# A change to a kernel

A Trainium2 kernel in raw Bass. Each change is traced through the code before it is run; then its result is given, and at the end why.

## The inputs

From the reference program:

~~~python
D_MODEL = 2048
BATCH = 1
SEQ = 1024
DEPTH = 1
CHUNK = 64
D_MIX = D_MODEL
EPS = 1e-6
A_WIDTH = D_MIX // 4
A_GROUPS = 4
A_GDIM = A_WIDTH // A_GROUPS
A_BLOCK = 128
B_HEAD_DIM = 64
B_HEADS = (D_MIX // 2) // B_HEAD_DIM
B_KV_HEADS = 4
B_GQA = B_HEADS // B_KV_HEADS
B_WIDTH = B_HEADS * B_HEAD_DIM
B_KV_WIDTH = B_KV_HEADS * B_HEAD_DIM
WINDOW = 128
WIN_CHUNKS = WINDOW // CHUNK
BAND = WIN_CHUNKS * CHUNK
C_WIDTH = D_MIX - A_WIDTH - B_WIDTH
POOL_SIZES = (2, 4, 8, 16)
C_GROUPS = 4
C_GDIM = C_WIDTH // C_GROUPS
REL_BUCKETS = 32
REL_MAX_DIST = 128
IN_SIZES = (A_WIDTH, A_WIDTH, A_WIDTH,
            B_WIDTH, B_KV_WIDTH, B_KV_WIDTH, B_WIDTH,
            C_WIDTH, C_WIDTH)
D_IN = A_WIDTH * 3 + B_WIDTH * 2 + B_KV_WIDTH * 2 + C_WIDTH * 2
kernel_name = "hybrid_gmlp_swa_pool_streaming_encoder"
_drawn_inputs = setup_inputs
def setup_inputs(seed: int = 0) -> dict:
    key = jax.random.key(seed)
    ks = jax.random.split(key, 13)
    f32 = jnp.float32
    n = lambda k, shape: jax.random.normal(k, shape, dtype=f32)
    return {
        "x": n(ks[0], (BATCH, SEQ, D_MODEL)),
        "norm_g": 1.0 + 0.1 * n(ks[1], (DEPTH, D_MODEL)),
        "w_in": n(ks[2], (DEPTH, D_MODEL, D_IN)) * D_MODEL ** -0.5,
        "a_ln_g": 1.0 + 0.1 * n(ks[3], (DEPTH, A_WIDTH)),
        "a_ln_b": 0.1 * n(ks[4], (DEPTH, A_WIDTH)),
        "a_w_s": n(ks[5], (DEPTH, A_GROUPS, A_BLOCK, A_BLOCK)) * A_BLOCK ** -0.5,
        "a_b_s": 1.0 + 0.1 * n(ks[6], (DEPTH, A_GROUPS, A_BLOCK)),
        "b_sinks": n(ks[7], (DEPTH, B_HEADS)),
        "rel_bias": 0.5 * n(ks[8], (REL_BUCKETS, B_HEADS)),
        "c_w_pool": n(ks[9], (DEPTH, C_GROUPS, C_GDIM, C_GDIM)) * C_GDIM ** -0.5,
        "c_scale": 1.0 + 0.1 * n(ks[10], (DEPTH, C_WIDTH)),
        "w_out": n(ks[11], (DEPTH, D_MIX, D_MODEL)) * D_MIX ** -0.5,
        "final_g": 1.0 + 0.1 * n(ks[12], (D_MODEL,)),
    }
def setup_inputs(seed=0):
    import zlib
    import numpy as np
    out = dict(_drawn_inputs(seed))
    spreads = {}
    factors = {'a_ln_g': 3.791,
     'a_ln_b': 3.707,
     'a_b_s': 2.991,
     'b_sinks': 33.159,
     'rel_bias': 3.246,
     'c_scale': 2.752}
    for name, (base, spread) in spreads.items():
        noise = np.random.default_rng([zlib.crc32(name.encode()), seed]).standard_normal(out[name].shape)
        drawn = base * np.exp(spread * noise) if base else spread * noise
        out[name] = __import__('jax').numpy.asarray(drawn.astype(out[name].dtype))
    for name, factor in factors.items():
        out[name] = (out[name] * factor).astype(out[name].dtype)
    return out
~~~

## The kernel

This version passes the check below. Parts that the changes do not touch are left out, as marked.

~~~python
import math
from contextlib import ExitStack
import numpy as np
import concourse.bass as bass
from concourse import mybir
ALU = mybir.AluOpType
ACT = mybir.ActivationFunctionType
AX = mybir.AxisListType
F32 = mybir.dt.float32
F32R = mybir.dt.float32r
P = 128
SEQ, D = 1024, 2048
HALVES = 2
HS = SEQ // HALVES
ST = HS // P
KT = D // P
CHUNK = 64
# ... lines 18 to 26 stand in the diff
TOTAL = 2 * GROUPS + 4
N_OUTPUTS = 6
G_LN = G_Q + 4
GW = 2048
# ... lines 31 to 33 left out
T_TILES = 34
M_A, M_C = 8, 12
# ... lines 36 to 41 left out
        return 8 + g - G_UA
    return 16 + (g - G_C) // 2
def is_t(g):
# ... lines 45 to 55 stand in the diff
    end = (G_VA, G_Q, G_OUT + 4, G_OUT + 8, G_OUT + 12, GROUPS)[u]
    if half == 1 and u == N_OUTPUTS - 1:
        last, end = (1, end) if st < 2 else (3, end + 4)
    else:
        last = ST - 1
    if st == last:
        eng.wait_ge(group_done, GROUPS * half + end)
    else:
        eng.wait_ge(bank_done[st], N_OUTPUTS * half + u + 1)
def tile_heads(i):
    return 8 * (i // 4) + i % 4, 8 * (i // 4) + 4 + i % 4
def build(nc, x, x_t, w, norm_g, ln_g, ln_b, w_s, b_s, sinks, rel_bias, one_hot, inv_count, w_pool,
          c_scale, final_g, out):
    table = nc.dram_tensor("rel_table", [CHUNK, HEADS, REL], F32).ap()
    with ExitStack() as ctx:
# ... lines 71 to 74 left out
        def sem(name):
            return ctx.enter_context(nc.semaphore(name))
        op_hi = sb("op_hi", [P, KT, HS], F32R)
        op_lo = sb("op_lo", [P, KT, HS], F32R)
        mix = sb("mix", [P, KT, HS])
        raw = sb("raw", [P, 2, GW])
        w_hi = sb("w_hi", [P, 2, GW], F32R)
        w_lo = sb("w_lo", [P, 2, GW], F32R)
        x_raw = sb("x_raw", [P, 2, HS])
        x_sq = sb("x_sq", [P, 2, HS])
        rstd_row = sb("rstd_row", [P, HS])
        k_hi = sb("k_hi", [P, KV_HEADS, CHUNK + HS], F32R)
        k_lo = sb("k_lo", [P, KV_HEADS, CHUNK + HS], F32R)
# ... lines 88 to 94 left out
        norm_g_sb = sb("norm_g_sb", [P, KT])
        ln_g_sb = sb("ln_g_sb", [P, 512])
        ln_b_sb = sb("ln_b_sb", [P, 512])
        w_s_sb = sb("w_s_sb", [P, 4, P])
        b_s_sb = sb("b_s_sb", [P, 4, P])
        sink_sb = sb("sink_sb", [P, HEADS])
        rel_sb = sb("rel_sb", [REL_BUCKETS, HEADS])
        one_hot_sb = sb("one_hot_sb", [REL_BUCKETS, REL])
        table_sb = sb("table_sb", [HEADS, REL])
        bias = sb("bias", [P, HEADS, P])
        inv_sb = sb("inv_sb", [P, 4, HIST])
        w_pool_sb = sb("w_pool_sb", [P, 4, P])
        c_scale_sb = sb("c_scale_sb", [P, 4])
        final_g_sb = sb("final_g_sb", [P, D])
        ones = sb("ones", [P, P])
# ... lines 110 to 112 left out
        eps_sb = sb("eps_sb", [P, 1])
        root_row = sb("root_row", [P, 4])
        rstd_col = sb("rstd_col", [P, 4])
        root_ln = sb("root_ln", [P, 4])
# ... lines 117 to 124 left out
        ssq = sb("ssq", [P, ST, 4])
        ssq_sum = sb("ssq_sum", [P, ST])
        root_y = sb("root_y", [P, ST])
        rstd_y = sb("rstd_y", [P, ST])
        pre, act = x_raw[:, 0, :], x_sq[:, 0, :]
        k_stage = (q_t, pre)
        residual = [probs, probs_t, q_t, aux]
        T = [psum(f"t_bank{i}") for i in range(2)]
# ... lines 133 to 143 stand in the diff
                                                       sem("x_acc_done"))
# ... lines 145 to 152 stand in the diff
        ln_var, ln_root, ln_done = sem("ln_var"), sem("ln_root"), sem("ln_done")
        q_hi_done, q_lo_done, k_hi_done, k_lo_done = (sem("q_hi_done"), sem("q_lo_done"), sem("k_hi_done"),
                                                      sem("k_lo_done"))
        k_saved = sem("k_saved")
        s_ready, shifted, exp_done, p_ready = sem("s_ready"), sem("shifted"), sem("exp_done"), sem("p_ready")
        pt_ready, pt_evac, o_ready, o_evac = sem("pt_ready"), sem("pt_evac"), sem("o_ready"), sem("o_evac")
        gate_fn, gate_used = sem("gate_fn"), sem("gate_used")
        sgu_ready, pool_in, pool_ready = sem("sgu_ready"), sem("pool_in"), sem("pool_ready")
        res_loaded = [sem(f"res_loaded{i}") for i in range(ST)]
        y_evac, y_scaled, y_inverted, ssq_done, ssq_summed, y_root, y_normed, y_stored = (sem("y_evac"), sem("y_scaled"), sem("y_inverted"), sem("ssq_done"), sem("ssq_summed"), sem("y_root"),
                                                        sem("y_normed"), sem("y_stored"))
# ... lines 164 to 166 left out
        def _(sp):
            def store(sp, half, st):
                if half == 0:
                    sp.wait_ge(y_normed, st + 1)
                else:
                    sp.wait_ge(y_normed, ST + 2 * st + 2)
                    sp.wait_ge(y_scaled, st + 1)
                s0 = HS * half + P * st
# ... lines 175 to 214 stand in the diff
                        sp.wait_ge(table_stored, 16)
                        for q0 in (0, CHUNK):
                            sp.dma_start(bias[q0:q0 + CHUNK, :, :],
                                         bass.AP(table.tensor, 127 - CHUNK, [[HEADS * REL - 1, CHUNK], [REL, HEADS], [1, P]])
                                         ).then_inc(bias_loaded, 16)
                    if G_OUT <= g < GROUPS and g % 4 == 1:
                        c = (g - G_OUT) // 4
                        n = 4 * half + c
                        if c == 0:
                            sp.wait_ge(m_lo_done, KT * (half + 1))
# ... lines 225 to 246 left out
        def _(pool):
            settled = [0]
            def settle(ins):
                settled[0] += 1
                ins.then_inc(pool_settled, 1)
                pool.wait_ge(pool_settled, settled[0])
# ... lines 253 to 264 left out
        def _(sc):
            def square_y(half, c, sts=range(ST)):
                for st in sts:
                    n = ST * (4 * half + c) + st
                    sc.wait_ge(y_evac, n + 1)
                    if n >= 1:
                        sc.wait_ge(ssq_done, n)
                    sc.activation(E[1][:], mix[:, 4 * st + c, :], ACT.Square,
                                  accum_out=ssq[:, st, c:c + 1]).then_inc(ssq_done, 1)
            def root_of_y(half):
# ... lines 275 to 305 stand in the diff
                    sc.activation(rstd_row[:], src, ACT.Square).then_inc(x_sq_done, 1)
                else:
# ... lines 308 to 322 stand in the diff
                if n >= 1:
                    sc.wait_ge(s_ready, 2 * n)
                for a in range(2):
                    rows = slice(64 * a, 64 * a + 64)
                    sc.activation(q_stack[rows, a, :], q_t[rows, 0:HS], ACT.Copy).then_inc(q_hi_done, 1)
            def mix_hi(half, kt):
                if kt < 12:
                    sc.wait_ge(x_read, 3 * half + kt // 4 + 1)
                else:
# ... lines 332 to 342 stand in the diff
                    G = GROUPS * half + g
                    if g == G_VA:
                        sc.wait_ge(v_saved, half + 1)
                        for st in range(ST):
                            wait_output(sc, bank_done, group_done, half, 0, st)
                            sc.activation(v[:, st, :], N[st][:, 0:256], ACT.Copy, scale=rstd_col[:, st:st + 1]
                                          ).then_inc(v_evac, 1)
                    if g == G_Q:
                        if half == 1:
                            sc.wait_ge(y_stored, 16 * ST)
                        for st in range(ST):
                            wait_output(sc, bank_done, group_done, half, 1, st)
                            sc.activation(mix[:, M_A:M_A + 4, P * st:P * st + P],
                                          N[st][:].rearrange("p (j d) -> p j d", j=4), ACT.Gelu,
                                          scale=rstd_col[:, st:st + 1]).then_inc(va_evac, 1)
                    if 2 <= G + 1 < TOTAL:
                        split_hi(G + 1)
# ... lines 360 to 370 stand in the diff
                        sc.activation(root_ln[:], mean_var[:, :, 1], ACT.Sqrt, bias=eps_sb[:]
                                      ).then_inc(ln_root, 1)
                    if g >= 1 and is_gate(g - 1):
                        n = GATES * half + gate_index(g - 1)
                        sc.wait_ge(t_evac, T_TILES * half + t_index(g - 1) + 1)
                        if n >= 1:
                            sc.wait_ge(gate_used, n)
                        if g - 1 < G_UA:
                            sc.activation(act[:, 0:HS], pre[:, 0:HS], ACT.Tanh, scale=0.5).then_inc(gate_fn, 1)
# ... lines 380 to 387 stand in the diff
                    if 0 <= n < PIECES:
                        m = PIECES * half + n
                        sc.wait_ge(pt_ready, m + 1)
                        if m >= 1:
                            sc.wait_ge(o_ready, m)
                        sc.activation(probs_t[:, 0:512], PT_bank[:], ACT.Copy).then_inc(pt_evac, 1)
# ... lines 394 to 402 left out
                    if g == G_OUT:
                        mix_hi(half, KT - 1)
                    if G_OUT + 4 <= g < GROUPS and g % 4 == 0:
                        square_y(half, (g - G_OUT) // 4 - 1)
                    if half == 1 and g == 0:
                        square_y(0, 3)
# ... lines 409 to 420 stand in the diff
            def settle(ins):
# ... lines 422 to 431 stand in the diff
                src = mix[:, kt, :] if half == 0 else x_raw[:, kt % 2, :]
                ve.wait_ge(x_hi_done, KT * half + kt + 1)
                ve.scalar_tensor_tensor(out=op_lo[:, kt, :], in0=src, scalar=norm_g_sb[:, kt:kt + 1],
                                        in1=op_hi[:, kt, :].bitcast(F32), op0=ALU.mult, op1=ALU.subtract
                                        ).then_inc(x_lo_done, 1)
            def mix_lo(half, kt):
                ve.wait_ge(m_hi_done, KT * half + kt + 1)
                ve.tensor_tensor(op_lo[:, kt, :], mix[:, kt, :], op_hi[:, kt, :].bitcast(F32), ALU.subtract
                                 ).then_inc(m_lo_done, 1)
            def take(half, g, dst):
                ve.tensor_tensor(dst, T[t_index(g) % 2][:], rstd_row[:], ALU.mult).then_inc(t_evac, 1)
                ve.wait_ge(t_evac, T_TILES * half + t_index(g) + 1)
            def gate_ready(half, g):
                ve.wait_ge(gate_fn, GATES * half + gate_index(g) + 1)
            def softmax_scores(half, n):
# ... lines 447 to 450 left out
                for c in range(2):
                    rows = slice(64 * c, 64 * c + 64)
                    for a in range(2):
                        last = ve.scalar_tensor_tensor(
# ... lines 455 to 464 left out
                settle(ve.tensor_reduce(row_max[:], scores, AX.X, ALU.max))
                settle(ve.tensor_tensor(row_max[:].rearrange("p (h t) -> p h t", h=2),
                                        row_max[:].rearrange("p (h t) -> p h t", h=2), sink4, ALU.max))
                ve.tensor_tensor(sink_d[:].rearrange("p (h t) -> p h t", h=2), sink4,
                                 row_max[:].rearrange("p (h t) -> p h t", h=2), ALU.subtract
# ... lines 470 to 485 stand in the diff
                    own, other = slice(64 * a, 64 * a + 64), slice(64 - 64 * a, 128 - 64 * a)
                    ve.tensor_tensor(q_stack[other, a, :], q_t[own, 0:HS], q_stack[own, a, :].bitcast(F32),
                                     ALU.subtract).then_inc(q_lo_done, 1)
# ... lines 489 to 504 left out
            def pool_means(half, j):
                window = POOLS[j]
                bufs, src = (probs_t, q_t), probs
                for m in range(j + 1):
                    lo, by, dst = 2 ** (m + 1) - 1, 2 ** m, bufs[m % 2]
# ... lines 510 to 512 left out
                last = ve.scalar_tensor_tensor(out=aux[:, HIST:HIST + HS], in0=src[:, HIST:HIST + HS],
                                               scalar=1.0 / window, in1=probs[:, HIST:HIST + HS],
                                               op0=ALU.mult, op1=ALU.subtract)
                if half == 0:
                    settle(last)
                    settle(ve.tensor_tensor(head_sum[:], src[:, HIST:2 * HIST], inv_sb[:, j, :], ALU.mult))
                    last = ve.tensor_tensor(aux[:, HIST:2 * HIST], head_sum[:], probs[:, HIST:2 * HIST],
                                            ALU.subtract)
                last.then_inc(pool_in, 1)
            def take_y(half, c, sts=range(ST)):
                for st in sts:
                    wait_output(ve, bank_done, group_done, half, 2 + c, st)
                    ve.wait_ge(res_loaded[st], 16 * (4 * half + c + 1))
                    ve.tensor_tensor(mix[:, 4 * st + c, :], N[st][:], residual[st][:, 0:512], ALU.add
                                     ).then_inc(y_evac, 1)
# ... lines 528 to 530 left out
            def norm_y(st):
                if st == 0:
                    ve.wait_ge(y_root, 1)
                    ve.reciprocal(rstd_y[:], root_y[:]).then_inc(y_inverted, 1)
                    ve.wait_ge(y_inverted, 1)
                row = mix[:, 4 * st:4 * st + 4, :].rearrange("p c d -> p (c d)")
                ve.scalar_tensor_tensor(out=row, in0=row, scalar=rstd_y[:, st:st + 1], in1=final_g_sb[:],
                                        op0=ALU.mult, op1=ALU.mult).then_inc(y_normed, 1)
            def weigh_y(c):
                ve.wait_ge(ssq_done, 16 + 4 * c + 4)
# ... lines 541 to 572 stand in the diff
                    if G_OUT + 4 <= g < GROUPS and g % 4 == 0:
                        take_y(half, (g - G_OUT) // 4 - 1)
# ... lines 575 to 583 stand in the diff
                        sum_ssq()
                    if half == 1 and 1 <= g <= ST:
# ... lines 586 to 610 stand in the diff
                        ve.tensor_copy(v_prev[0:64, 1:ST, :], v[64:128, 0:ST - 1, :]).then_inc(v_ready, 1)
                    if g == G_Q:
                        for st in range(ST):
# ... lines 614 to 656 left out
                    if h >= 0 and is_gate(h):
# ... lines 658 to 679 left out
                        else:
                            j = (h - G_C) // 2
                            ve.wait_ge(pool_ready, 4 * half + j + 1)
                            ve.scalar_tensor_tensor(out=mix[:, M_C + j, :], in0=E[1][:],
                                                    scalar=c_scale_sb[:, j:j + 1], in1=act[:, 0:HS],
                                                    op0=ALU.mult, op1=ALU.mult).then_inc(gate_used, 1)
# ... lines 686 to 688 left out
                    if g == G_OUT - 1:
                        for kt in range(KT - 1):
                            mix_lo(half, kt)
                    if g == G_OUT:
                        mix_lo(half, KT - 1)
# ... lines 694 to 700 stand in the diff
                return part[:, slot, at:at + n]
            def three(psum_out, stat, mov, first, last):
# ... lines 703 to 715 stand in the diff
                    mm = three(bank[:], (w_tile(w_hi, G % 2, at, P), w_tile(w_lo, G % 2, at, P)),
# ... lines 717 to 723 stand in the diff
                if n >= 2:
                    pe.wait_ge(t_evac, n - 1)
# ... lines 726 to 738 stand in the diff
                    if k % (len(kts) // 2) == 0:
                        split_ready(G, k // (len(kts) // 2))
                    if g >= G_OUT and g < G_OUT + 4:
                        pe.wait_ge(m_lo_done, KT * half + kt + 1)
                    for st in sts:
                        pos = slice(P * st, P * st + P)
                        if kt == 0:
                            n_free(half, g, st)
                        mm = three(N[st][:, 0:width], (op_hi[:, kt, pos], op_lo[:, kt, pos]),
                                   (w_tile(w_hi, G % 2, width * k, width), w_tile(w_lo, G % 2, width * k, width)),
# ... lines 749 to 754 stand in the diff
                    pe.wait_ge(y_evac, ST * 3 + st + 1)
                if g == G_VA:
                    pe.wait_ge(v_evac, ST * half + st + 1)
# ... lines 758 to 762 left out
            def scores(half, n):
# ... lines 764 to 770 left out
                for a in range(2):
                    for tl in range(2):
                        q0 = P * (2 * tp + tl)
                        for part in (k_hi, k_lo):
                            mm = pe.matmul(S_bank[a][:, WINDOW * tl:WINDOW * tl + WINDOW], q_stack[:, a, q0:q0 + P],
# ... lines 776 to 778 left out
            def transpose(half, n):
# ... lines 780 to 783 left out
                for b in range(4):
                    mm = pe.transpose(PT_bank[:, P * b:P * b + P], probs[:, P * b:P * b + P], ident[:])
                mm.then_inc(pt_ready, 1)
            def values(half, n):
# ... lines 788 to 793 left out
                for tl in range(2):
                    st = 2 * tp + tl
                    for a in range(2):
                        kv = 2 * (i // 4) + a
                        d, at = slice(64 * kv, 64 * kv + 64), (2 * a + tl) * P
                        for c, vals in enumerate((v_prev, v)):
                            mm = pe.matmul(O_bank[64 * a:64 * a + 64, P * tl + 64 * c:P * tl + 64 * c + 64],
                                           vals[:, st, d], probs_t[:, at + 64 * c:at + 64 * c + 64],
                                           start=True, stop=True)
                mm.then_inc(o_ready, 1)
            for half in range(HALVES):
# ... lines 805 to 815 stand in the diff
                        t_tile(half, g)
                    elif g < G_VA:
                        n_group(half, g, 256, range(8 * (g - G_V), 8 * (g - G_V) + 8))
                    elif g < G_Q:
                        n_group(half, g, 512, range(4 * (g - G_VA), 4 * (g - G_VA) + 4))
                    else:
                        k0 = 4 * ((g - G_OUT) % 4)
# ... lines 823 to 836 stand in the diff
                        values(half, g - SLOT_PV)
                    if 0 <= g - SLOT_PT < PIECES:
# ... lines 839 to 841 left out
                    if G_UA <= g < G_GA:
# ... lines 843 to 846 left out
                        for st in range(ST):
                            mm = pe.matmul(E[0][:, P * st:P * st + P], mix[:, M_A + j, P * st:P * st + P],
# ... lines 849 to 867 left out
    def rows(m, at, width):
        part = m[:, at:at + width].reshape(KT, P, width).transpose(1, 0, 2)
        n = GW // width
        return part.reshape(P, KT // n, GW).transpose(1, 0, 2)
    span = lambda a, n: np.arange(a, a + n)
    pair = lambda base, i: np.concatenate([span(base + DH * h, DH) for h in tile_heads(i)])
    parts = [tile(span(2560 + P * p, P)) for p in range(2)]
# ... lines 875 to 885 left out
    return np.ascontiguousarray(np.concatenate(parts, axis=0))
# ... lines 887 to 889 left out
    (x, norm_g, w_in, a_ln_g, a_ln_b, a_w_s, a_b_s, b_sinks, rel_bias, c_w_pool, c_scale, w_out, final_g) = (
        np.asarray(a) for a in (x, norm_g, w_in, a_ln_g, a_ln_b, a_w_s, a_b_s, b_sinks, rel_bias, c_w_pool,
                                c_scale, w_out, final_g))
    heads = np.array([h for i in range(8) for h in tile_heads(i)])
    one_hot = (t5_bucket(np.arange(REL) - 127)[None, :] == np.arange(REL_BUCKETS)[:, None]).astype(np.float32)
# ... lines 895 to 919 left out
~~~

## The check

Each version is built for the chip and then run in the instruction-level simulator with its race detector on. The run must end, and the outputs must be finite and agree with the reference within bounds. A version can fail by a data race, a semaphore race, a deadlock, NaN or inf, wrong values, a read of memory that it has not written, or a refusal by the build. The simulator fills memory that was never written with NaN and refuses most reads of bytes that still belong to an earlier tile. The race detector takes semaphore waits and drains, with what follows from them, as order. Queue order serves between TensorE's matmuls and transposes, except in the row-tile case below; on another engine it does not order a compute instruction's write after an earlier compute instruction's read, whatever the distance. It also counts as data races, when nothing orders them, two engines on one PSUM bank and 32-partition quadrant, reads included; two matmuls from different row tiles of one tiling mode into one bank and quadrant; and two Pool instructions in which different Q7 cores both read or both write the same 16 partitions, the cores being counted from each operand's start partition. A wait on an engine's compute instruction covers its earlier compute instructions. Most reads of SBUF or PSUM bytes last written under another tensor's name are refused, padding included.

## Change 1, to the kernel above

~~~diff
--- before.py
+++ after.py
@@ -18,9 +18,11 @@
 HEADS, KV_HEADS, DH = 16, 4, 64
 EPS = 1e-6
 REL_BUCKETS, REL_MAX_DIST = 32, 128
+COLS = 256
 REL = 192
 WINDOW = 3 * CHUNK
 POOLS = (2, 4, 8, 16)
+SQUARES_LAG = 6
 HIST = 16
 G_K, G_V, G_VA, G_Q, G_UA, G_GA, G_C, G_OUT, GROUPS = 0, 2, 4, 8, 24, 28, 32, 40, 56
 G_LAST = GROUPS - 4
@@ -45,11 +47,15 @@
     return g < G_V or G_Q <= g < G_OUT
 def is_gate(g):
     return (G_Q <= g < G_UA and g % 2 == 1) or G_UA <= g < G_C or (G_C <= g < G_OUT and g % 2 == 1)
-def split_index(G, sub):
-    return 2 * sub + G if G < 2 else 2 * G + sub
-def wait_loaded(eng, raw_loaded, first_loaded, G, sub):
+def split_parts(G):
+    return 4 if G < 2 else 2
+def split_index(G, part):
+    return 2 * part + G if G < 2 else 2 * (G - 2) + 8 + part
+def x_load(kt):
+    return kt if kt < 4 else 4 + (kt - 4) // 2
+def wait_loaded(eng, raw_loaded, first_loaded, G, part):
     if G < 2:
-        eng.wait_ge(first_loaded[2 * G + sub], 16)
+        eng.wait_ge(first_loaded[4 * G + part], 16)
     else:
         eng.wait_ge(raw_loaded[G % 2], 16 * (G // 2))
 def wait_output(eng, bank_done, group_done, half, u, st):
@@ -133,11 +139,12 @@
         N = [psum(f"n_bank{i}") for i in range(4)]
         E = [psum(f"e_bank{i}") for i in range(2)]
         S_bank, PT_bank, O_bank = (N[0], N[3]), N[1], N[2]
+        act_warm = sem("act_warm")
         raw_loaded = [sem(f"raw_loaded{i}") for i in range(2)]
-        first_loaded = [sem(f"first_loaded{i}") for i in range(4)]
+        first_loaded = [sem(f"first_loaded{i}") for i in range(8)]
         hi_done, lo_done, group_done = sem("hi_done"), sem("lo_done"), sem("group_done")
         norm_g_loaded = sem("norm_g_loaded")
-        x_loaded = [sem(f"x_loaded{i}") for i in range(KT // 2)]
+        x_loaded = [sem(f"x_loaded{i}") for i in range(x_load(KT - 1) + 1)]
         x_raw_loaded = [sem(f"x_raw_loaded{i}") for i in range(2)]
         bank_done = [sem(f"bank_done{i}") for i in range(ST)]
         x_hi_done, x_lo_done, x_sq_done, x_acc_done = (sem("x_hi_done"), sem("x_lo_done"), sem("x_sq_done"),
@@ -145,8 +152,7 @@
         x_read = sem("x_read")
         m_hi_done, m_lo_done = sem("m_hi_done"), sem("m_lo_done")
         consts_loaded, consts_set = sem("consts_loaded"), sem("consts_set")
-        table_done, table_copied, table_stored, bias_loaded = (sem("table_done"), sem("table_copied"),
-                                                               sem("table_stored"), sem("bias_loaded"))
+        table_copied, table_stored, bias_loaded = sem("table_copied"), sem("table_stored"), sem("bias_loaded")
         stats_done, root_done, rstd_done = sem("stats_done"), sem("root_done"), sem("rstd_done")
         t_evac, v_evac, v_saved, va_evac = sem("t_evac"), sem("v_evac"), sem("v_saved"), sem("va_evac")
         v_ready = sem("v_ready")
@@ -175,40 +181,43 @@
                 sp.dma_start(out[s0:s0 + P, :], mix[:, 4 * st:4 * st + 4, :].rearrange("p c d -> p (c d)")
                              ).then_inc(y_stored, 16)
             def load_group(G):
-                sp.wait_ge(lo_done, max(2 * (G - 1), 4))
+                sp.wait_ge(lo_done, split_index(G - 2, split_parts(G - 2) - 1) + 1)
                 g = G % GROUPS if G < 2 * GROUPS else G % GROUPS + G_LAST
                 sp.dma_start(raw[:, G % 2, :], w[g]).then_inc(raw_loaded[G % 2], 16)
-            def load_first(G, sub):
-                sp.dma_start(raw[:, G, 1024 * sub:1024 * sub + 1024], w[G, :, 1024 * sub:1024 * sub + 1024]
-                             ).then_inc(first_loaded[2 * G + sub], 16)
-            def load_x(a):
-                sp.dma_start(mix[:, 2 * a:2 * a + 2, :].rearrange("p k s -> p (k s)"),
-                             x_t[0, a // 2, :, 1024 * (a % 2):1024 * (a % 2) + 1024]).then_inc(x_loaded[a], 16)
-            sp.dma_start(norm_g_sb[:], norm_g).then_inc(norm_g_loaded, 16)
-            load_first(0, 0)
-            for a in range(KT // 4):
-                load_x(a)
-            load_first(1, 0)
-            for a in range(KT // 4, KT // 2):
-                load_x(a)
-            load_first(0, 1)
-            load_first(1, 1)
+            def load_first(G, part):
+                sp.dma_start(raw[:, G, 512 * part:512 * part + 512], w[G, :, 512 * part:512 * part + 512]
+                             ).then_inc(first_loaded[4 * G + part], 16)
+            def load_x(kt, n):
+                sp.dma_start(mix[:, kt:kt + n, :].rearrange("p k s -> p (k s)"),
+                             x_t[0, kt // 4, :, HS * (kt % 4):HS * (kt % 4 + n)]).then_inc(x_loaded[x_load(kt)], 16)
             def rows(a, n):
                 return bass.AP(a.tensor, 0, [[0, P], [1, n]])
-            for dst, src in ((rel_sb[:], rel_bias), (one_hot_sb[:], one_hot), (sink_sb[:], rows(sinks, HEADS)),
-                             (ln_g_sb[:], rows(ln_g, 512)), (ln_b_sb[:], rows(ln_b, 512)),
-                             (w_s_sb[:].rearrange("p g i -> p (g i)"), w_s),
-                             (b_s_sb[:].rearrange("p g i -> p (g i)"), rows(b_s, 512)),
-                             (inv_sb[:].rearrange("p g i -> p (g i)"), rows(inv_count, 4 * HIST)),
-                             (w_pool_sb[:].rearrange("p g i -> p (g i)"), w_pool), (c_scale_sb[:], c_scale),
-                             (final_g_sb[:], rows(final_g, D))):
-                sp.dma_start(dst, src).then_inc(consts_loaded, 16)
+            def load_constants():
+                for dst, src in ((rel_sb[:], rel_bias), (one_hot_sb[:], one_hot), (sink_sb[:], rows(sinks, HEADS)),
+                                 (ln_g_sb[:], rows(ln_g, 512)), (ln_b_sb[:], rows(ln_b, 512)),
+                                 (w_s_sb[:].rearrange("p g i -> p (g i)"), w_s),
+                                 (b_s_sb[:].rearrange("p g i -> p (g i)"), rows(b_s, 512)),
+                                 (inv_sb[:].rearrange("p g i -> p (g i)"), rows(inv_count, 4 * HIST)),
+                                 (w_pool_sb[:].rearrange("p g i -> p (g i)"), w_pool), (c_scale_sb[:], c_scale),
+                                 (final_g_sb[:], rows(final_g, D))):
+                    sp.dma_start(dst, src).then_inc(consts_loaded, 16)
+            load_first(0, 0)
+            sp.dma_start(norm_g_sb[:], norm_g).then_inc(norm_g_loaded, 16)
+            for part in range(4):
+                if part > 0:
+                    load_first(0, part)
+                n = 1 if part == 0 else 2
+                for kt in range(4 * part, 4 * part + 4, n):
+                    load_x(kt, n)
+                load_first(1, part)
             for half in range(HALVES):
                 for g in range(GROUPS + 4 * half):
                     G = GROUPS * half + g
                     if G + 2 < TOTAL:
                         load_group(G + 2)
-                    if half == 0 and g == 2:
+                    if half == 0 and g == 1:
+                        load_constants()
+                    if half == 0 and g == G_VA:
                         sp.wait_ge(table_copied, 1)
                         sp.dma_start(table.rearrange("q h r -> h q r"),
                                      table_sb[:].unsqueeze(1).broadcast_to([HEADS, CHUNK, REL])).then_inc(table_stored, 16)
@@ -275,31 +284,34 @@
                 sc.wait_ge(ssq_summed, half + 1)
                 sc.activation(root_y[:], ssq_sum[:], ACT.Sqrt, bias=eps_sb[:], scale=1.0 / D
                               ).then_inc(y_root, 1)
-            def finish_pair(p):
-                two = slice(2 * p, 2 * p + 2)
-                sc.wait_ge(ssq_summed, 2 + p)
-                sc.activation(root_y[:, two], ssq_sum[:, two], ACT.Sqrt, bias=eps_sb[:], scale=1.0 / D
+            def finish(st):
+                col = slice(st, st + 1)
+                sc.wait_ge(ssq_summed, 2 + st)
+                sc.activation(root_y[:, col], ssq_sum[:, col], ACT.Sqrt, bias=eps_sb[:], scale=1.0 / D
                               ).then_inc(y_root, 1)
-                sc.wait_ge(y_inverted, 2 + p)
-                for st in range(2 * p, 2 * p + 2):
-                    row = mix[:, 4 * st:4 * st + 2, :].rearrange("p c d -> p (c d)")
-                    sc.activation(row, row, ACT.Copy, scale=rstd_y[:, st:st + 1]).then_inc(y_scaled, 1)
-            def split_hi(G, subs=(0, 1)):
-                for sub in subs:
-                    wait_loaded(sc, raw_loaded, first_loaded, G, sub)
+                sc.wait_ge(y_inverted, 2 + st)
+                row = mix[:, 4 * st:4 * st + 2, :].rearrange("p c d -> p (c d)")
+                sc.activation(row, row, ACT.Copy, scale=rstd_y[:, col]).then_inc(y_scaled, 1)
+            def split_hi(G, parts=(0, 1)):
+                for part in parts:
+                    wait_loaded(sc, raw_loaded, first_loaded, G, part)
                     if G >= 2:
                         sc.wait_ge(group_done, G - 1)
-                    part = slice(1024 * sub, 1024 * sub + 1024)
+                    width = GW // split_parts(G)
+                    part = slice(width * part, width * part + width)
                     sc.activation(w_hi[:, G % 2, part], raw[:, G % 2, part], ACT.Copy).then_inc(hi_done, 1)
+            def x_tile(half, kt):
+                return mix[:, kt, :] if half == 0 else x_raw[:, kt % 2, :]
             def x_hi(half, kt):
-                src = mix[:, kt, :] if half == 0 else x_raw[:, kt % 2, :]
                 if half == 0:
-                    sc.wait_ge(x_loaded[kt // 2], 16)
+                    sc.wait_ge(x_loaded[x_load(kt)], 16)
                 else:
                     sc.wait_ge(x_raw_loaded[kt % 2], 16 * (kt // 2 + 1))
                     sc.wait_ge(group_done, G_LAST + kt // 4 + 1)
-                sc.activation(op_hi[:, kt, :], src, ACT.Copy, scale=norm_g_sb[:, kt:kt + 1]
+                sc.activation(op_hi[:, kt, :], x_tile(half, kt), ACT.Copy, scale=norm_g_sb[:, kt:kt + 1]
                               ).then_inc(x_hi_done, 1)
+            def x_square(half, kt):
+                src = x_tile(half, kt)
                 if kt == 0:
                     if half == 1:
                         sc.wait_ge(t_evac, T_TILES)
@@ -308,15 +320,14 @@
                     if kt >= 3:
                         sc.wait_ge(x_acc_done, (KT - 1) * half + kt - 2)
                     sc.activation(x_sq[:, kt % 2, :], src, ACT.Square).then_inc(x_sq_done, 1)
-            def k_tile_hi(half):
+            def k_tile_hi(half, pair):
                 if half == 1:
                     sc.wait_ge(k_saved, 2)
-                for pair in range(2):
-                    sc.wait_ge(t_evac, T_TILES * half + pair + 1)
-                    for a in range(2):
-                        for to in (a, 1 - a):
-                            sc.activation(k_hi[64 * to:64 * to + 64, 2 * pair + a, CHUNK:CHUNK + HS],
-                                          k_stage[pair][64 * a:64 * a + 64, 0:HS], ACT.Copy).then_inc(k_hi_done, 1)
+                sc.wait_ge(t_evac, T_TILES * half + pair + 1)
+                for a in range(2):
+                    for to in (a, 1 - a):
+                        sc.activation(k_hi[64 * to:64 * to + 64, 2 * pair + a, CHUNK:CHUNK + HS],
+                                      k_stage[pair][64 * a:64 * a + 64, 0:HS], ACT.Copy).then_inc(k_hi_done, 1)
             def q_tile_hi(half, i):
                 n = 8 * half + i
                 sc.wait_ge(t_evac, T_TILES * half + t_index(G_Q + 2 * i) + 1)
@@ -332,11 +343,17 @@
                     sc.wait_ge(group_done, GROUPS * half + G_OUT)
                 sc.wait_ge(gate_used, GATES * (half + 1) - (1 if kt < KT - 1 else 0))
                 sc.activation(op_hi[:, kt, :], mix[:, kt, :], ACT.Copy).then_inc(m_hi_done, 1)
-            sc.wait_ge(norm_g_loaded, 16)
-            for G, sub, kts in ((0, 0, range(8)), (1, 0, range(8, KT)), (0, 1, ()), (1, 1, ())):
-                split_hi(G, (sub,))
-                for kt in kts:
+            sc.wait_ge(consts_set, 1)
+            sc.activation(root_ln[:], ones[:, 0:4], ACT.Copy).then_inc(act_warm, 1)
+            for part in range(4):
+                split_hi(0, (part,))
+                if part == 0:
+                    sc.wait_ge(norm_g_loaded, 16)
+                for kt in range(4 * part, 4 * part + 4):
                     x_hi(0, kt)
+                    if kt >= SQUARES_LAG:
+                        x_square(0, kt - SQUARES_LAG)
+                split_hi(1, (part,))
             sc.wait_ge(consts_set, 3)
             for half in range(HALVES):
                 for g in range(GROUPS + 4 * half):
@@ -360,11 +377,17 @@
                     if half == 1 and g == 0:
                         for kt in range(12, KT):
                             x_hi(1, kt)
+                            x_square(1, kt)
+                    if half == 0 and g == 1:
+                        for kt in range(KT - SQUARES_LAG, KT):
+                            x_square(0, kt)
                     if g == G_V + 1:
                         sc.wait_ge(stats_done, half + 1)
-                        sc.activation(rstd_row[:], E[0][:], ACT.Sqrt, bias=eps_sb[:], scale=1.0 / D
+                        if half == 0:
+                            sc.activation(table_sb[:], E[0][0:HEADS, 0:REL], ACT.Copy).then_inc(table_copied, 1)
+                        sc.activation(root_row[:], E[0][:, COLS:COLS + ST], ACT.Sqrt, bias=eps_sb[:], scale=1.0 / D
                                       ).then_inc(root_done, 1)
-                        sc.activation(root_row[:], E[1][:, 0:4], ACT.Sqrt, bias=eps_sb[:], scale=1.0 / D
+                        sc.activation(rstd_row[:], E[1][:], ACT.Sqrt, bias=eps_sb[:], scale=1.0 / D
                                       ).then_inc(root_done, 1)
                     if g == G_LN - 1:
                         sc.wait_ge(ln_var, half + 1)
@@ -380,8 +403,8 @@
                         else:
                             sc.activation(act[:, 0:HS], pre[:, 0:HS], ACT.Gelu if g - 1 < G_GA else ACT.Silu
                                           ).then_inc(gate_fn, 1)
-                    if g == G_V + 1:
-                        k_tile_hi(half)
+                    if g in (G_VA, G_VA + 1):
+                        k_tile_hi(half, g - G_VA)
                     if G_Q <= g - 1 < G_UA and (g - 1 - G_Q) % 2 == 0:
                         q_tile_hi(half, (g - 1 - G_Q) // 2)
                     n = g - 1 - SLOT_PT
@@ -409,12 +432,16 @@
                         root_of_y(0)
                     if half == 1 and g == GROUPS:
                         square_y(1, 3, range(2))
-                        finish_pair(0)
+                    if half == 1 and g == GROUPS + 1:
+                        for st in range(2):
+                            finish(st)
                     if half == 0 and g > G_LAST:
                         for kt in range(4 * (g - G_LAST - 1), 4 * (g - G_LAST)):
                             x_hi(1, kt)
-            square_y(1, 3, range(2, ST))
-            finish_pair(1)
+                            x_square(1, kt)
+            for st in range(2, ST):
+                square_y(1, 3, (st,))
+                finish(st)
         @block.vector
         def _(ve):
             settled = [0]
@@ -422,10 +449,11 @@
                 settled[0] += 1
                 ins.then_inc(dve_settled, 1)
                 ve.wait_ge(dve_settled, settled[0])
-            def split_lo(G, subs=(0, 1)):
-                for sub in subs:
-                    ve.wait_ge(hi_done, split_index(G, sub) + 1)
-                    part = slice(1024 * sub, 1024 * sub + 1024)
+            def split_lo(G, parts=(0, 1)):
+                for part in parts:
+                    ve.wait_ge(hi_done, split_index(G, part) + 1)
+                    width = GW // split_parts(G)
+                    part = slice(width * part, width * part + width)
                     ve.tensor_tensor(w_lo[:, G % 2, part], raw[:, G % 2, part], w_hi[:, G % 2, part].bitcast(F32),
                                      ALU.subtract).then_inc(lo_done, 1)
             def x_lo(half, kt):
@@ -470,16 +498,15 @@
                                  ).then_inc(shifted, 1)
                 ve.tensor_tensor(scores, scores, row_max[:].unsqueeze(2).broadcast_to([P, 4, P]),
                                  ALU.subtract).then_inc(shifted, 1)
-            def k_tile_lo(half):
-                for pair in range(2):
-                    for a in range(2):
-                        own = slice(64 * a, 64 * a + 64)
-                        ve.wait_ge(k_hi_done, 8 * half + 4 * pair + 2 * a + 1)
-                        for to in (a, 1 - a):
-                            ve.tensor_tensor(k_lo[64 * to:64 * to + 64, 2 * pair + a, CHUNK:CHUNK + HS],
-                                             k_stage[pair][own, 0:HS],
-                                             k_hi[own, 2 * pair + a, CHUNK:CHUNK + HS].bitcast(F32),
-                                             ALU.subtract).then_inc(k_lo_done, 1)
+            def k_tile_lo(half, pair):
+                for a in range(2):
+                    own = slice(64 * a, 64 * a + 64)
+                    ve.wait_ge(k_hi_done, 8 * half + 4 * pair + 2 * a + 1)
+                    for to in (a, 1 - a):
+                        ve.tensor_tensor(k_lo[64 * to:64 * to + 64, 2 * pair + a, CHUNK:CHUNK + HS],
+                                         k_stage[pair][own, 0:HS],
+                                         k_hi[own, 2 * pair + a, CHUNK:CHUNK + HS].bitcast(F32),
+                                         ALU.subtract).then_inc(k_lo_done, 1)
             def q_tile_lo(half, i):
                 for a in range(2):
                     ve.wait_ge(q_hi_done, 16 * half + 2 * i + a + 1)
@@ -541,32 +568,30 @@
                 for st in range(ST):
                     tile = mix[:, 4 * st + c, :]
                     settle(ve.tensor_tensor(tile, tile, final_g_sb[:, 512 * c:512 * c + 512], ALU.mult))
-            def finish_pair(p):
-                two = slice(2 * p, 2 * p + 2)
-                take_y(1, 3, range(2 * p, 2 * p + 2))
-                ve.wait_ge(ssq_done, 30 + 2 * p)
-                ve.tensor_reduce(ssq_sum[:, two], ssq[:, two, :], AX.X, ALU.add).then_inc(ssq_summed, 1)
-                ve.wait_ge(y_root, 2 + p)
-                ve.reciprocal(rstd_y[:, two], root_y[:, two]).then_inc(y_inverted, 1)
-                ve.wait_ge(y_inverted, 2 + p)
-                for st in range(2 * p, 2 * p + 2):
-                    tile = mix[:, 4 * st + 2, :]
-                    ve.tensor_scalar(tile, tile, rstd_y[:, st:st + 1], None, ALU.mult).then_inc(y_normed, 1)
-                    tile = mix[:, 4 * st + 3, :]
-                    ve.scalar_tensor_tensor(out=tile, in0=tile, scalar=rstd_y[:, st:st + 1],
-                                            in1=final_g_sb[:, 1536:2048], op0=ALU.mult, op1=ALU.mult
-                                            ).then_inc(y_normed, 1)
-            ve.wait_ge(norm_g_loaded, 16)
-            for G, sub, kts in ((0, 0, range(8)), (1, 0, range(8, KT)), (0, 1, ()), (1, 1, ())):
-                split_lo(G, (sub,))
-                for kt in kts:
-                    x_lo(0, kt)
+            def finish_sum(st):
+                ve.wait_ge(ssq_done, 29 + st)
+                ve.tensor_reduce(ssq_sum[:, st:st + 1], ssq[:, st, :], AX.X, ALU.add).then_inc(ssq_summed, 1)
+            def finish(st):
+                ve.wait_ge(y_root, 2 + st)
+                ve.reciprocal(rstd_y[:, st:st + 1], root_y[:, st:st + 1]).then_inc(y_inverted, 1)
+                ve.wait_ge(y_inverted, 2 + st)
+                tile = mix[:, 4 * st + 2, :]
+                ve.tensor_scalar(tile, tile, rstd_y[:, st:st + 1], None, ALU.mult).then_inc(y_normed, 1)
+                tile = mix[:, 4 * st + 3, :]
+                ve.scalar_tensor_tensor(out=tile, in0=tile, scalar=rstd_y[:, st:st + 1],
+                                        in1=final_g_sb[:, 1536:2048], op0=ALU.mult, op1=ALU.mult
+                                        ).then_inc(y_normed, 1)
             ve.memset(k_hi[:, :, 0:CHUNK].bitcast(F32), 0.0)
             ve.memset(k_lo[:, :, 0:CHUNK].bitcast(F32), 0.0)
             ve.memset(v_prev[:], 0.0)
             settle(ve.memset(hist[:], 0.0))
-            ve.wait_ge(consts_loaded, 16 * 11)
-            settle(ve.memset(w_s_sb[64:128, :, 0:64], 0.0))
+            for part in range(4):
+                split_lo(0, (part,))
+                if part == 0:
+                    ve.wait_ge(norm_g_loaded, 16)
+                for kt in range(4 * part, 4 * part + 4):
+                    x_lo(0, kt)
+                split_lo(1, (part,))
             for half in range(HALVES):
                 for g in range(GROUPS + 4 * half):
                     G = GROUPS * half + g
@@ -575,9 +600,15 @@
                     if half == 1 and g == 0:
                         take_y(0, 3)
                     if half == 1 and g == GROUPS:
-                        finish_pair(0)
+                        take_y(1, 3, range(2))
                     if 2 <= G + 1 < TOTAL:
                         split_lo(G + 1)
+                    if half == 1 and g == GROUPS:
+                        for st in range(2):
+                            finish_sum(st)
+                    if half == 1 and g == GROUPS + 1:
+                        for st in range(2):
+                            finish(st)
                     if half == 1 and g == 0:
                         for kt in range(12, KT):
                             x_lo(1, kt)
@@ -586,25 +617,26 @@
                         norm_y(g - 1)
                     if half == 1 and g in (G_OUT + 6, G_OUT + 10, G_OUT + 14):
                         weigh_y((g - G_OUT - 6) // 4)
-                    if g == 1 and half == 0:
-                        ve.wait_ge(table_done, 1)
-                        ve.tensor_copy(table_sb[:], E[0][0:HEADS, 0:REL]).then_inc(table_copied, 1)
+                    if g == G_V + 1 and half == 0:
+                        ve.wait_ge(consts_loaded, 16 * 11)
+                        settle(ve.memset(w_s_sb[64:128, :, 0:64], 0.0))
                     if g == 1 and half == 1:
                         for part in (k_hi, k_lo):
                             ve.tensor_copy(part[:, :, 0:CHUNK], part[:, :, HS:HS + CHUNK].bitcast(F32)
                                            ).then_inc(k_saved, 1)
                     if g == G_V + 1:
+                        ve.wait_ge(root_done, 2 * half + 1)
+                        ve.reciprocal(rstd_col[:], root_row[:]).then_inc(rstd_done, 1)
                         ve.wait_ge(root_done, 2 * half + 2)
                         ve.reciprocal(rstd_row[:], rstd_row[:]).then_inc(rstd_done, 1)
-                        ve.reciprocal(rstd_col[:], root_row[:]).then_inc(rstd_done, 1)
                         ve.wait_ge(rstd_done, 2 * half + 2)
-                        for pair in range(2):
-                            take(half, pair, k_stage[pair][:, 0:HS])
                         if half == 1:
                             ve.tensor_copy(v_prev[0:64, 0, :], v[64:128, ST - 1, :]).then_inc(v_saved, 1)
                         else:
                             ve.memset(v_prev[0:64, 0, :], 0.0).then_inc(v_saved, 1)
-                        k_tile_lo(half)
+                    if g in (G_VA, G_VA + 1):
+                        take(half, g - G_VA, k_stage[g - G_VA][:, 0:HS])
+                        k_tile_lo(half, g - G_VA)
                     if g == G_VA:
                         ve.wait_ge(v_evac, ST * (half + 1))
                         ve.tensor_copy(v_prev[64:128, :, :], v[0:64, :, :]).then_inc(v_ready, 1)
@@ -694,7 +726,10 @@
                     if half == 0 and g > G_LAST:
                         for kt in range(4 * (g - G_LAST - 1), 4 * (g - G_LAST)):
                             x_lo(1, kt)
-            finish_pair(1)
+            for st in range(2, ST):
+                take_y(1, 3, (st,))
+                finish_sum(st)
+                finish(st)
         @block.tensor
         def _(pe):
             def w_tile(part, slot, at, n):
@@ -703,13 +738,14 @@
                 pe.matmul(psum_out, stat[0], mov[0], start=first, stop=False)
                 pe.matmul(psum_out, stat[0], mov[1], start=False, stop=False)
                 return pe.matmul(psum_out, stat[1], mov[0], start=False, stop=last)
-            def split_ready(G, s):
-                pe.wait_ge(lo_done, split_index(G, s) + 1)
-            def t_products(half, g, sub):
+            def split_ready(G, part):
+                pe.wait_ge(lo_done, split_index(G, part) + 1)
+            def t_products(half, g, part):
                 G = GROUPS * half + g
                 bank = T[t_index(g) % 2]
-                split_ready(G, sub)
-                for kt in range(8 * sub, 8 * sub + 8):
+                split_ready(G, part)
+                n = KT // split_parts(G)
+                for kt in range(n * part, n * part + n):
                     if g == 0:
                         pe.wait_ge(x_lo_done, KT * half + kt + 1)
                     at = P * kt
@@ -717,7 +753,7 @@
                                (op_hi[:, kt, :], op_lo[:, kt, :]), kt == 0, kt == KT - 1)
                     if g == G_OUT - 1 and kt % 4 == 3 and kt < KT - 1:
                         mm.then_inc(x_read, 1)
-                if sub == 1:
+                if part == split_parts(G) - 1:
                     mm.then_inc(group_done, 1)
             def t_free(half, g):
                 n = T_TILES * half + t_index(g)
@@ -726,13 +762,13 @@
             def k_tiles(half):
                 t_free(half, 0)
                 t_free(half, 1)
-                for sub in range(2):
+                for part in range(split_parts(GROUPS * half)):
                     for g in range(2):
-                        t_products(half, g, sub)
+                        t_products(half, g, part)
             def t_tile(half, g):
                 t_free(half, g)
-                for sub in range(2):
-                    t_products(half, g, sub)
+                for part in range(2):
+                    t_products(half, g, part)
             def n_group(half, g, width, kts, sts=range(ST)):
                 G = GROUPS * half + g
                 for k, kt in enumerate(kts):
@@ -749,6 +785,21 @@
                                    kt == 0, kt == KT - 1)
                         if kt == KT - 1 and st != sts[-1]:
                             mm.then_inc(bank_done[st], 1)
+                mm.then_inc(group_done, 1)
+            def last_groups():
+                g = GROUPS + 2
+                for st in (2, 3):
+                    for k in range(8):
+                        G, kt, at = GROUPS + g + k // 4, 8 + k, 512 * (k % 4)
+                        if k % 2 == 0:
+                            split_ready(G, k % 4 // 2)
+                        pos = slice(P * st, P * st + P)
+                        mm = three(N[st][:], (op_hi[:, kt, pos], op_lo[:, kt, pos]),
+                                   (w_tile(w_hi, G % 2, at, 512), w_tile(w_lo, G % 2, at, 512)), False, kt == KT - 1)
+                        if st == 3 and k == 3:
+                            mm.then_inc(group_done, 1)
+                    if st == 2:
+                        mm.then_inc(bank_done[st], 1)
                 mm.then_inc(group_done, 1)
             def n_free(half, g, st):
                 if g == G_V and half == 1:
@@ -805,11 +856,6 @@
                 for g in range(GROUPS + 4 * half):
                     if g == 0:
                         k_tiles(half)
-                        if half == 0:
-                            pe.wait_ge(consts_set, 3)
-                            pe.wait_ge(consts_loaded, 16 * 11)
-                            pe.matmul(E[0][0:HEADS, 0:REL], rel_sb[:], one_hot_sb[:], start=True, stop=True
-                                      ).then_inc(table_done, 1)
                     elif g == 1:
                         pass
                     elif is_t(g):
@@ -823,14 +869,19 @@
                         sts = range(ST)
                         if half == 1 and g >= G_LAST:
                             sts = range(2) if g < GROUPS else range(2, ST)
-                        n_group(half, g, 512, range(k0, k0 + 4), sts)
+                        if g < GROUPS + 2:
+                            n_group(half, g, 512, range(k0, k0 + 4), sts)
+                        elif g == GROUPS + 2:
+                            last_groups()
                     if g == 2:
                         pe.wait_ge(x_acc_done, (KT - 1) * (half + 1))
                         if half == 0:
-                            pe.wait_ge(table_copied, 1)
-                        pe.matmul(E[0][:], ones[:], rstd_row[:], start=True, stop=True)
+                            pe.wait_ge(consts_set, 3)
+                            pe.wait_ge(consts_loaded, 16 * 11)
+                            pe.matmul(E[0][0:HEADS, 0:REL], rel_sb[:], one_hot_sb[:], start=True, stop=True)
+                        pe.matmul(E[1][:], ones[:], rstd_row[:], start=True, stop=True)
                         for st in range(ST):
-                            mm = pe.matmul(E[1][:, st:st + 1], rstd_row[:, P * st:P * st + P], ones[:, 0:1],
+                            mm = pe.matmul(E[0][:, COLS + st:COLS + st + 1], rstd_row[:, P * st:P * st + P], ones[:, 0:1],
                                            start=True, stop=True)
                         mm.then_inc(stats_done, 1)
                     if 0 <= g - SLOT_PV < PIECES:
~~~

### Trace

1. Hunks, in order.
- Constants `COLS = 256`, `SQUARES_LAG = 6`.
- `split_parts`, `split_index`, `x_load`, `wait_loaded`: groups 0 and 1 go in four parts.
- Semaphores: `act_warm` added, `first_loaded` 8, `x_loaded` 10, `table_done` removed.
- SP: new `lo_done` wait, 512-wide first loads, constants at g=1, table store at `G_VA`.
- ACT: `finish` per st; `x_square` split from `x_hi`; `k_tile_hi` per pair.
- ACT prologue: warm-up write to `root_ln`, lagged squares.
- ACT g=3: table copy from `E[0]`, `root_row` from `E[0]`, `rstd_row` from `E[1]`; K tiles at g=4, 5; new tail.
- DVE: `split_lo` widths, `k_tile_lo` per pair, `finish_sum`, `finish`, memsets first, `consts_loaded` wait at g=3, reciprocals swapped, `take` at g=4, 5.
- PE: `t_products` by parts, `last_groups` on `N[2]`, `N[3]`, table matmul at g=2, E banks swapped.

2. Split counts. ACT issues (0,0), (1,0), (0,1) up to (1,3), and DVE follows the same order. `2 * part + G` gives 0 to 7; G=2 starts at 8 and G=4 part 1 is 13. A 512-wide part holds kt 4p to 4p+3 at `P * kt`, matching `n = KT // 4`. In half 1, G=56 and 57 both have two parts. The counts agree.

3. Reuse of `raw`. `load_group(2)` waits `lo_done` ≥ 7, the last read of slot 0. `load_group(3)` waits 8, `load_group(4)` waits 10, and `load_group(115)` waits the last part of 113. Each `split_lo` waited on its `hi_done`, so the ACT read is covered too.

4. x loads. kt 0 to 3 use semaphores 0 to 3; pairs starting at 4, 6, … 14 use 4 to 9, and `x_load(5) = 4`, `x_load(15) = 9`. Each semaphore has one DMA, so each wait for 16 has one meaning.

5. Can the lagged squares stall? The prologue squares kt 0 to 9; kt 10 to 15 follow at ACT g=1, after `split_hi(2)`, which needs `group_done` ≥ 1 and the load of step 3. PE waits `x_acc_done` 15 only after group 2, so nothing cycles. The Gelu write to `mix[:, 8:12]` at g=8 follows these reads on ACT. The chain `x_sq_done`, Pool, `x_acc_done`, `stats_done`, and ACT's wait at g=3 orders it. The Pool body is left out, including where it raises `consts_set`.

6. Warm-up. It reads `ones[:, 0:4]` after `consts_set` ≥ 1; which Pool write gives that first increment is left out. Nothing waits on `act_warm`. Is the later Sqrt write to `root_ln` then unordered? ACT waits `ln_var` from DVE, which earlier waited on `hi_done` from later ACT instructions, and such a wait covers the warm-up.

7. Late constants. SP issues them after `load_group(3)`, which needs only the prologue. The removed DVE wait returns at g=3, ahead of the settled `w_s_sb` memset; no printed DVE line before it reads a constant other than `norm_g_sb`, which keeps its wait. PE waits `16 * 11` before reading `rel_sb`.

8. Bank `E[0]`. The table fills partitions 0–15, columns 0–191; the column sums go to 256–259 with `start=True`. The Trainium skill, PSUM — Partial Sum Buffer, states that a first matmul clears the written bits of the bank, not the data, and that untouched bytes stay readable. Every matmul here is a single group, so the table survives. That page warns of different row tiles writing one bank. The K=32 table operands start at partition 0, as do the K=128 operands, so no second row position appears. All readers are ACT, behind `stats_done` on the last matmul.

9. Bank `E[1]`. ACT uses it as the output of `square_y(0, 3)` at half 1, g=0, after the last `x_square`, so `x_acc_done` does not cover it. PE's group G=58 waits `lo_done`, which follows `split_hi(58)` at ACT g=1, issued after those squares. That chain orders PE's full-bank write.

10. Statistics. `root_done` 2h+1 is `root_row` and 2h+2 is `rstd_row`, matching the swapped DVE waits. DVE waits `rstd_done` 2h+2 before raising `v_saved`, which ACT waits on before using `rstd_col`. SP waits `table_copied` at g=4, after `load_group(6)` needs `lo_done` 14 from DVE g=3; both come from g=3 work.

11. K tiles. At g=4 ACT evacuates v, runs `split_hi(5)` with `group_done` ≥ 4, then waits `t_evac` 34h+1. DVE runs `split_lo(5)`, `take`, then waits `k_hi_done` 8h+1 and 8h+3. At g=5 the values are 34h+2, 8h+5, 8h+7. No wait points forward. The `take` at g=5 waits its own `t_evac`, covering the pair-0 DVE reads of `q_t`; later `hi_done` waits cover the ACT reads. The later writers of `q_t` and `pre` are left out. In half 1 `k_saved` ≥ 2 still precedes `k_hi`, and `k_lo` through `k_hi_done`.

12. `last_groups`. G is 114 for k 0–3 and 115 for k 4–7, kt 8 to 15, continuing with `start=False` in separate banks. `split_hi(115)` needs `group_done` 114, reached before this block, so both weight slots can fill. `group_done` becomes 115 at st 3, k 3 and 116 at the end; `wait_output` for st 3 asks 56+60 = 116. `bank_done[2]` gets its twelfth increment and the wait asks 6+5+1 = 12. DVE then reads `N[2]` while PE writes `N[3]`, a different bank.

13. Tail counts. DVE g=56: `y_evac` goes to 29 and 30, `split_lo(113)` runs, then `finish_sum` waits `ssq_done` 29 and 30, raised by squares n=28 and 29 after `split_hi(113)`. `ssq_summed` reaches 2 and 3. At g=57 both engines split 114 first; then `y_root` and `y_inverted` reach 2 and 3 alternately. For st 2: `y_evac` 31, `ssq_done` 31, the other three 4; st 3 adds one. The stores ask `y_normed` 6, 8, 10, 12 and `y_scaled` 1 to 4, as raised. Where SP places them is left out.

14. Tail accesses. ACT rewrites chunks 0–1 after `y_inverted`, which covers the earlier `weigh_y`. DVE rewrites chunk 3 after the `ssq_done` wait that covers ACT's read of it. The `rstd_y` write follows the `norm_y` reads through `ssq_summed` and `y_root`. Columns of `root_y`, `ssq_sum` and `rstd_y` are disjoint per st. `tensor_reduce` maps [128, 4] to [128, 1], and ACT may read PSUM.

15. Weighing. No printed line yields a fault. The riskiest new access is the table sharing `E[0]` with the column sums; it is closed by disjoint columns, queue order at one row position, and `sc.wait_ge(stats_done, half + 1)`. The remaining doubt lies in the omitted Pool lines behind the warm-up read, then in that bank sharing. The forecast is a pass.

Verdict before the run: it passes the check (chance of passing: 70 in 100).

### Result

The version passed the check.

## Why change 1 passed

A near version failed with a data race:

~~~text
PsumBankConflict: PSUM bank conflict (core 0): DVE READ(e_bank0) and the earlier PE WRITE(e_bank0) both use PSUM bank 6, partitions 0-31, and nothing orders them: the earlier instruction is PE instruction #198 and engine DVE is only synchronized with PE instructions through #193.
Prior Instruction I-4368 :  PE Matmult out=[dt.float32@e_bank0_set+259:[[512, 128], [1, 1]]] in=[dt.float32@ones_set:[[128, 128], [1, 1]], dt.float32@rstd_row_set+384:[[512, 128], [1, 128]]] start_tensor_calc=True stop_tensor_calc=True tile_size=(128, 128) tile_position=(0, 0)  update:S[stats_done]++1
[cut]
~~~

From that version to this one:

~~~diff
--- before.py
+++ after.py
@@ -153,6 +153,5 @@
         m_hi_done, m_lo_done = sem("m_hi_done"), sem("m_lo_done")
         consts_loaded, consts_set = sem("consts_loaded"), sem("consts_set")
-        table_done, table_copied, table_stored, bias_loaded = (sem("table_done"), sem("table_copied"),
-                                                               sem("table_stored"), sem("bias_loaded"))
+        table_copied, table_stored, bias_loaded = sem("table_copied"), sem("table_stored"), sem("bias_loaded")
         stats_done, root_done, rstd_done = sem("stats_done"), sem("root_done"), sem("rstd_done")
         t_evac, v_evac, v_saved, va_evac = sem("t_evac"), sem("v_evac"), sem("v_saved"), sem("va_evac")
@@ -385,4 +384,6 @@
                     if g == G_V + 1:
                         sc.wait_ge(stats_done, half + 1)
+                        if half == 0:
+                            sc.activation(table_sb[:], E[0][0:HEADS, 0:REL], ACT.Copy).then_inc(table_copied, 1)
                         sc.activation(root_row[:], E[0][:, COLS:COLS + ST], ACT.Sqrt, bias=eps_sb[:], scale=1.0 / D
                                       ).then_inc(root_done, 1)
@@ -618,6 +619,4 @@
                         weigh_y((g - G_OUT - 6) // 4)
                     if g == G_V + 1 and half == 0:
-                        ve.wait_ge(table_done, 1)
-                        ve.tensor_copy(table_sb[:], E[0][0:HEADS, 0:REL]).then_inc(table_copied, 1)
                         ve.wait_ge(consts_loaded, 16 * 11)
                         settle(ve.memset(w_s_sb[64:128, :, 0:64], 0.0))
@@ -880,6 +879,5 @@
                             pe.wait_ge(consts_set, 3)
                             pe.wait_ge(consts_loaded, 16 * 11)
-                            pe.matmul(E[0][0:HEADS, 0:REL], rel_sb[:], one_hot_sb[:], start=True, stop=True
-                                      ).then_inc(table_done, 1)
+                            pe.matmul(E[0][0:HEADS, 0:REL], rel_sb[:], one_hot_sb[:], start=True, stop=True)
                         pe.matmul(E[1][:], ones[:], rstd_row[:], start=True, stop=True)
                         for st in range(ST):
~~~

The riskiest place is bank `E[0]`, which now holds both the table (partitions 0–15, columns 0–191) and the column sums (columns 256–259). The rule comes from the Trainium skill, PSUM — Partial Sum Buffer: two engines must not use one bank and 32-partition quadrant at once, even on disjoint columns, reads included.

The near version copied the table on DVE after `ve.wait_ge(table_done, 1)`, raised by the table matmul. Five matmuls follow it, one into `E[1]` and four into `E[0]`, which fits the message: DVE was synchronized through #193, and the conflict is with #198. That instruction writes `e_bank0_set+259`, which is `COLS + st` for st = 3, and raises `stats_done`. In the original kernel the same DVE copy was protected because PE ran `pe.wait_ge(table_copied, 1)` before writing `E[0]` again, and the column sums went to `E[1]`.

This version moves the copy to ACT, behind `sc.wait_ge(stats_done, half + 1)`. That increment sits on the last of these matmuls, and matmuls complete in order, so all of these `E[0]` writes are done. The table copy and the `root_row` Sqrt then read the bank from one engine. The data survives the later `start=True` matmuls because they clear bits, not data. A chip run of this version: not run.

The trace in hindsight. Step 8 decided it: the readers of the table and column sums are all on ACT behind `stats_done`, the line the near version's DVE copy lacked. Step 15 credited "disjoint columns" too; these keep the table's data intact but give no protection against a bank conflict, as the near version's message shows. Steps 5, 6, 11 and 13 rested on left-out lines (Pool body, `consts_set`, `ln_var`, later writers of `q_t` and `pre`, store placement). The pass settles in the simulator the warm-up read of `ones` and the K=32 table matmul sharing a bank with the K=128 matmuls.

To carry over. When a change packs a second matmul result into a PSUM bank and 32-partition quadrant that already hold one, check that each reader of that bank waits on the last matmul into the bank, not only on the matmul that made its own columns, or that PE waits for that reader before it writes the bank again, and that readers on different engines are ordered.
